# A change to a kernel

A Trainium2 kernel in Tile. Each change is traced through the code before it is run; then its result is given, and at the end why.

## The inputs

From the reference program:

~~~python
D_MODEL = 1024
BATCH = 1
SEQ = 512
DEPTH = 2
CTX_LEN = 256
GRID_W = 64
HEAD_DIM = 64
A_HEADS = 8
A_KV_HEADS = 2
A_WINDOW = 128
A_BLOCK = 128
B_HEADS = 8
NA_KH = 8
NA_KW = 16
NA_QCOLS = 16
NA_BAND = 32
C_HEADS = 4
C_DK = 128
C_DV = 128
D_HEADS = 4
D_DK = 64
D_DV = 128
D_GATE_RANK = 16
D_GATE_NORM = 16.0
CHUNK = 32
N_BRANCH = 4
D_FF = 4 * D_MODEL
ROPE_BASE = 10000.0
EPS = 1e-6
NEG_INF = -1e30
A_QW = A_HEADS * HEAD_DIM
A_KVW = A_KV_HEADS * HEAD_DIM
B_W = B_HEADS * HEAD_DIM
C_KW = C_HEADS * C_DK
C_VW = C_HEADS * C_DV
D_KW = D_HEADS * D_DK
D_VW = D_HEADS * D_DV
BRANCH_W = 512
IN_NAMES = ('a_q', 'a_k', 'a_v', 'b_q', 'b_k', 'b_v', 'c_q', 'c_f_fwd', 'c_f_bwd', 'c_i', 'c_g',
            'd_q', 'd_k', 'd_v', 'd_gk_fwd', 'd_gk_bwd', 'd_g', 'merge')
IN_SIZES = (A_QW, A_KVW, A_KVW, B_W, B_W, B_W, C_KW, C_KW, C_KW, C_VW, C_VW,
            D_KW, D_KW, D_VW, D_GATE_RANK, D_GATE_RANK, D_VW, N_BRANCH * D_MODEL)
IN_WIDTH = sum(IN_SIZES)
def setup_inputs(seed: int = 0) -> dict:
    key = jax.random.key(seed)
    ks = jax.random.split(key, 20)
    f32 = jnp.float32
    def nrm(k, shape, s):
        return jax.random.normal(k, shape, f32) * s
    return {
        'x': nrm(ks[0], (BATCH, SEQ, D_MODEL), 1.0),
        'c': nrm(ks[1], (BATCH, D_MODEL), 1.0),
        'ctx': nrm(ks[2], (BATCH, CTX_LEN, D_MODEL), 1.0),
        'c_ctx': nrm(ks[3], (D_MODEL,), 1.0),
        'w_mod': nrm(ks[4], (DEPTH, D_MODEL, 6 * D_MODEL), 0.5 * D_MODEL ** -0.5),
        'b_mod': nrm(ks[5], (DEPTH, 6 * D_MODEL), 0.02),
        'norm_gains': 1.0 + nrm(ks[6], (DEPTH, 4, D_MODEL), 0.1),
        'w_in': nrm(ks[7], (DEPTH, D_MODEL, IN_WIDTH), D_MODEL ** -0.5),
        'a_sink': nrm(ks[8], (DEPTH, A_HEADS), 0.5),
        'b_rel_bias': nrm(ks[9], (DEPTH, B_HEADS, 2 * NA_KH - 1, 2 * NA_KW - 1), 0.5),
        'c_lower_bounds': nrm(ks[10], (DEPTH, C_KW), 0.1),
        'c_norm': 1.0 + nrm(ks[11], (DEPTH, C_DV), 0.1),
        'd_gate_up': nrm(ks[12], (DEPTH, 2, D_GATE_RANK, D_KW), D_GATE_RANK ** -0.5),
        'd_gate_bias': nrm(ks[13], (DEPTH, 2, D_KW), 0.1),
        'd_norm': 1.0 + nrm(ks[14], (DEPTH, D_DV), 0.1),
        'w_branch': nrm(ks[15], (DEPTH, N_BRANCH, BRANCH_W, D_MODEL), BRANCH_W ** -0.5),
        'w_out': nrm(ks[16], (DEPTH, D_MODEL, D_MODEL), D_MODEL ** -0.5),
        'w_ff1': nrm(ks[17], (DEPTH, D_MODEL, D_FF), D_MODEL ** -0.5),
        'w_ff2': nrm(ks[18], (DEPTH, D_FF, D_MODEL), D_FF ** -0.5),
    }
def setup_inputs(seed=0):
    import zlib
    import numpy as np
    out = dict(_drawn_inputs(seed))
    spreads = {}
    factors = {'a_sink': 8.0, 'b_rel_bias': 4.307, 'c_lower_bounds': 8.0, 'd_gate_bias': 4.201}
    for name, (base, spread) in spreads.items():
        noise = np.random.default_rng([zlib.crc32(name.encode()), seed]).standard_normal(out[name].shape)
        drawn = base * np.exp(spread * noise) if base else spread * noise
        out[name] = __import__('jax').numpy.asarray(drawn.astype(out[name].dtype))
    for name, factor in factors.items():
        out[name] = (out[name] * factor).astype(out[name].dtype)
    return out
~~~

## The kernel

This version passes the check below. Parts that the changes do not touch are left out, as marked.

~~~python
from contextlib import ExitStack
import numpy as np
import concourse.bass as bass
import concourse.tile as tile
from concourse import mybir
F32 = mybir.dt.float32
F32R = mybir.dt.float32r
BF16 = mybir.dt.bfloat16
U8 = mybir.dt.uint8
AF = mybir.ActivationFunctionType
ALU = mybir.AluOpType
AX = mybir.AxisListType
D = 1024
NLAT = 512
NTOK = 768
DEPTH = 2
FF = 4096
EPS = 1e-6
NEG = -1e30
_SIZES = dict(a_q=512, a_k=128, a_v=128, b_q=512, b_k=512, b_v=512, c_q=512, c_ff=512, c_fb=512, c_i=512,
              c_g=512, d_q=256, d_k=256, d_v=512, gk_f=16, gk_b=16, d_g=512, merge=4096)
_OFF = {}
# ... lines 23 to 26 left out
HALVES = ((0, 384), (384, 384))
LAT = ((0, 512),)
def run_all(gen):
    for _ in gen:
        pass
class Weights:
    NR, NH = 2, 3
    def __init__(self, b, wp, n):
        self.b, self.wp, self.n = b, wp, n
        self.specs = []
        self.pos = self.nsplit = self.ndma = self.freed = 0
        self.raw, self.parts = {}, {}
        self.pool_share = 0.0
        self.credit = 0.0
        self.extra = 0
        self.hold = False
    def dma(self):
        i = self.ndma
        if self.hold:
            t = self.b.u("wr")[:, :1024]
        else:
            t = self.b.w.tile([128, 1024], F32, tag="wr", name=f"wr{i}")
        self.b.nc.sync.dma_start(t, self.wp[i])
        self.raw[i] = t
        self.ndma += 1
    def split(self):
# ... lines 53 to 61 left out
        else:
            hi = self.b.w.tile([128, 1024], F32R, tag="wh", name=f"wh{i}")
            lo = self.b.w.tile([128, 1024], F32R, tag="wl", name=f"wl{i}")
        nc.scalar.activation(hi, raw, AF.Copy)
        self.credit += self.pool_share
        if self.credit >= 1.0:
            self.credit -= 1.0
            nc.gpsimd.tensor_tensor(lo, raw, hi.bitcast(F32), op=ALU.subtract)
        else:
            nc.vector.tensor_tensor(lo, raw, hi.bitcast(F32), op=ALU.subtract)
        self.parts[i] = (hi, lo)
        self.nsplit += 1
        while not self.hold and self.ndma < min(self.n, self.nsplit + self.NR):
            self.dma()
    def fill(self):
        while not self.hold and self.nsplit < self.n and self.nsplit - self.freed < self.NH:
            self.split()
    def more(self):
        if self.nsplit < self.n:
            self.extra = -1
            self.split()
            self.extra = 0
    def next(self, spec):
        i = self.pos
        self.specs.append(spec)
        self.pos += 1
        if self.nsplit <= i:
            self.split()
        self.fill()
        return self.parts.pop(i)
    def done(self, n=1):
        self.freed += n
class Builder:
    def __init__(self, tc, a, np_pieces):
        self.tc, self.nc, self.a = tc, tc.nc, a
        self.np_pieces = np_pieces
        self.uid = 0
        self.side = []
        self.bank = 0
    def nm(self, s):
        self.uid += 1
        return f"{s}_{self.uid}"
    def u(self, name, dt=F32):
        return self.p.tile([128, 1536], dt, tag="u", name=self.nm(name))
    def v(self, name, dt=F32):
        return self.p.tile([128, 1024], dt, tag="v", name=self.nm(name))
    def small(self, shape, name, dt=F32):
        return self.sm.tile(shape, dt, tag="sm", name=self.nm(name))
    def t5(self, name):
        return self.p.tile([128, 512], F32, tag="t", name=self.nm(name))
    def psd(self, name="pd"):
        return self.pd.tile([128, 512], F32, tag="d", name=self.nm(name))
    def pss(self, name="ps"):
        return self.psS.tile([128, 1024], F32, tag="S", name=self.nm(name))
    def psq(self, name="pq"):
        return self.pq.tile([128, 512], F32, tag="q", name=self.nm(name))
    def step(self, n=1):
        for _ in range(n):
            while self.side:
                try:
                    next(self.side[0])
                    break
                except StopIteration:
                    self.side.pop(0)
    def drain(self, left=0):
        while len(self.side) > left:
            run_all(self.side.pop(0))
    def finish(self, gen):
        while gen in self.side:
            run_all(self.side.pop(0))
    def load(self, name, shape, src, after=None):
        t = self.cp.tile(shape, F32, name=name)
        if after is not None:
            self.nc.gpsimd.tensor_copy(t[(slice(None),) + (slice(0, 1),) * (len(shape) - 1)].rearrange(
                "p a b -> p (a b)") if len(shape) == 3 else t[:, 0:1], after)
        (self.nc.gpsimd if after is None else self.nc.sync).dma_start(t, src)
        return t
    def consts_first(self):
        nc, a, cp = self.nc, self.a, self.cp
        self.ident = self.load("ident", [128, 128], a["ident"])
        self.ngT = self.load("ngT", [128, 4, 8], a["ngT"])
        self.bmod = self.load("bmod", [128, 2, 6, 8], a["bmod"])
        self.gbias = self.load("gbias", [128, 2, 4], a["gbias"])
        self.mhalf = cp.tile([128, 8], F32, name="mhalf")
        nc.gpsimd.memset(self.mhalf, -0.5)
        self.ones = cp.tile([128, 128], F32, name="ones")
        nc.gpsimd.memset(self.ones, 1.0)
    def consts(self):
        nc, a, cp, load = self.nc, self.a, self.cp, self.load
        after = self.mods[:, 1, 7, 0:1]
        self.gain = load("gain", [128, 4], a["gain"], after)
        lm = self.v("lmask")
        nc.gpsimd.tensor_copy(lm[:, 0:1], after)
        nc.sync.dma_start(lm.rearrange("p (b t) -> p b t", b=8), a["lmask"])
        self.lmask = cp.tile([128, 8, 128], U8, name="lmask8")
        nc.vector.tensor_copy(self.lmask, lm.rearrange("p (b t) -> p b t", b=8))
        self.clb = load("clb", [128, 2, 4], a["clb"], after)
        self.sink = load("sink", [128, 2, 8], a["sink"].partition_broadcast(128), after)
        self.nsink = cp.tile([128, 2, 8], F32, name="nsink")
        nc.gpsimd.tensor_scalar(self.nsink, self.sink, -1.0, None, op0=ALU.mult)
        am = self.t5("amask")
        nc.gpsimd.tensor_copy(am[:, 0:1], after)
        nc.sync.dma_start(am[:, :256], a["amask"])
        self.amask = cp.tile([128, 256], BF16, name="amaskb")
        self.identb = cp.tile([128, 128], BF16, name="identb")
        nc.vector.tensor_copy(self.amask, am[:, :256])
        nc.vector.tensor_copy(self.identb, self.ident)
        lb = cp.tile([128, 6, 4], F32, name="lb")
        c0, c1 = self.clb[:, 0, :], self.clb[:, 1, :]
        nc.vector.tensor_tensor(lb[:, 0], c0, c1, op=ALU.max)
        nc.vector.tensor_tensor(lb[:, 1], c0, lb[:, 0], op=ALU.subtract)
        nc.vector.tensor_tensor(lb[:, 2], c1, lb[:, 0], op=ALU.subtract)
        nc.scalar.activation(lb[:, 1:3], lb[:, 1:3], AF.Exp)
        nc.vector.tensor_tensor(lb[:, 0], lb[:, 1], lb[:, 2], op=ALU.add)
        nc.vector.reciprocal(lb[:, 0], lb[:, 0])
        nc.vector.tensor_tensor(lb[:, 1], lb[:, 1], lb[:, 0], op=ALU.mult)
        nc.vector.tensor_tensor(lb[:, 2], lb[:, 2], lb[:, 0], op=ALU.mult)
        nc.vector.tensor_tensor(lb[:, 3], lb[:, 1], lb[:, 2], op=ALU.add)
        nc.vector.tensor_tensor(lb[:, 4], lb[:, 3], lb[:, 1], op=ALU.subtract)
        nc.vector.tensor_scalar(lb[:, 5], lb[:, 4], -1.0, 1.0, op0=ALU.mult, op1=ALU.add)
        self.lb, self.omlb = lb[:, 4], lb[:, 5]
    def mod_dot(self, t, cb, dst, junk):
        nc = self.nc
        for w, c in enumerate(cb):
            nc.vector.scalar_tensor_tensor(junk, t, 1.0, c, op0=ALU.mult, op1=ALU.mult, accum_out=dst[:, w:w + 1])
    def mod_end(self, l, g, nw, mods, k=slice(None)):
        nc = self.nc
        d = mods[:, g, k, :nw]
        n = d.shape[1]
        if g in (1, 4):
            i = 2 * l + (g == 4)
            ng, n1 = (t[:, i, k, None].to_broadcast([128, n, nw]) for t in (self.ngT, self.n1))
            nc.vector.tensor_tensor(d, d, ng, op=ALU.mult)
            nc.vector.tensor_tensor(d, d, n1, op=ALU.add)
        else:
            nc.vector.tensor_tensor(d, d, self.bmod[:, l, g, k, None].to_broadcast([128, n, nw]), op=ALU.add)
    def wmT(self, l, g, k):
        t = self.w.tile([128, 1024], F32, tag="wr", name=self.nm("wm"))
        self.nc.sync.dma_start(t, self.a["wmT"][l * 4 + (0, 1, None, 2, 3)[g], k])
        return t
    def mod_feature(self, groups, mods):
# ... lines 203 to 210 left out
        for i, (l, g, nw, k) in enumerate(jobs):
            if i + 1 < len(jobs):
                ts.append(self.wmT(*jobs[i + 1][:2], jobs[i + 1][3]))
            self.mod_dot(ts.pop(0), cb[:nw], mods[:, g, k], junk)
            if k == 7:
                self.mod_end(l, g, nw, mods)
            yield
    def mod_gate(self, l, g, nw, out):
# ... lines 219 to 222 left out
        for w in range(nw):
            nc.gpsimd.memset(acc[w], 0.0)
            nc.sync.dma_start(acc[w][0:1, :], self.a["b_mod"][l:l + 1, g * 1024:(g + 1) * 1024])
        def piece(k):
            t = self.w.tile([128, 1024], F32, tag="wr", name=self.nm("wm"))
            nc.sync.dma_start(t, self.a["wmg"][l, g // 3, k])
            return t
        ts = [piece(0)]
        yield
        for k in range(8):
            if k < 7:
                ts.append(piece(k + 1))
            t = ts.pop(0)
            for w in range(nw):
# ... lines 237 to 240 left out
        for w in range(nw):
            ps = self.pss("gv")
            for h in range(2):
                nc.tensor.matmul(ps[:, h * 512:(h + 1) * 512], self.ones, acc[w][:, h * 512:(h + 1) * 512],
                                 start=True, stop=True)
            t = self.v("gvec")
            nc.vector.tensor_tensor(t, ps, ng, op=ALU.mult)
            out.append(t)
        yield
    def start(self):
        nc, cp, a = self.nc, self.cp, self.a
        cb = [self.v("cb") for _ in range(2)]
        nc.sync.dma_start(cb[0], a["crow"][0].partition_broadcast(128))
        wm = [self.wmT(0, 0, 0)]
        nc.sync.dma_start(cb[1], a["crow"][1].partition_broadcast(128))
        wm.append(self.wmT(0, 1, 0))
        cvec = cp.tile([128, 8, 2], F32, name="cvec")
        nc.scalar.dma_start(cvec, a["cvec"])
# ... lines 259 to 263 left out
        self.sc = cp.tile([128, 8, 2], F32, name="csilu")
        nc.scalar.activation(self.sc, cvec, AF.Sigmoid)
        nc.gpsimd.tensor_tensor(self.sc, self.sc, cvec, op=ALU.mult)
        self.n1 = cp.tile([128, 4, 8], F32, name="n1")
        for l in range(2):
            for i, g in enumerate((1, 4)):
                n1 = self.n1[:, 2 * l + i]
                nc.gpsimd.tensor_scalar(n1, self.bmod[:, l, g], 1.0, 1.0, op0=ALU.mult, op1=ALU.add)
                nc.gpsimd.tensor_tensor(n1, n1, self.ngT[:, 2 * l + i], op=ALU.mult)
        junk = self.v("mj")
        src = self.x_src(0, 0)
        xs = []
        for t in range(6):
            xt = self.u("xt")[:, :1024]
            nc.sync.dma_start(xt, src[t])
            xs.append(xt)
            if t < 2:
                wm.extend(self.wmT(0, g, t + 1) for g in range(2) if len(wm) < 4)
        ss = self.small([128, 8], "ss")
        hT = self.hT = self.new_hT()
        def mod(k):
            for g in range(2):
                self.mod_dot(wm.pop(0), cb, self.mods[:, g, k], junk)
                self.mod_end(0, g, 2, self.mods, slice(k, k + 1))
        def norm():
            for t, xt in enumerate(xs):
                jk = self.t5("sq")
                for h in range(2):
                    nc.scalar.activation(jk, xt[:, h * 512:(h + 1) * 512], AF.Square, accum_out=ss2[:, 2 * t + h:2 * t + h + 1])
                nc.gpsimd.tensor_tensor(ss[:, t:t + 1], ss2[:, 2 * t:2 * t + 1], ss2[:, 2 * t + 1:2 * t + 2], op=ALU.add)
                r = self.rstd(ss[:, t:t + 1], 1, 1.0 / D, nc.gpsimd)
                if t % 2:
                    nc.vector.tensor_scalar(xt, xt, r, None, op0=ALU.mult)
                else:
                    nc.scalar.activation(xt, xt, AF.Identity, scale=r)
# ... lines 299 to 301 left out
        def first(k):
# ... lines 303 to 309 left out
            for t, xt in enumerate(xs):
                nc.tensor.transpose(px[:, t * 128:(t + 1) * 128], xt[:, k * 128:(k + 1) * 128], self.ident)
            hs = []
            for w, (t0, t1) in enumerate(((0, NLAT), (NLAT, NTOK))):
                h = self.t5("h0")[:, :t1 - t0]
                nc.scalar.activation(h, px[:, t0:t1], AF.Identity, scale=self.mods[:, 1, k, w:w + 1],
                                     bias=self.mods[:, 0, k, w:w + 1])
                hs.append((h, hT[0][:, k, t0:t1], hT[1][:, k, t0:t1]))
            for h, hi, lo in hs:
                nc.scalar.activation(hi, h, AF.Copy)
                (nc.vector if k in (0, 7) else nc.gpsimd).tensor_tensor(lo, h, hi.bitcast(F32), op=ALU.subtract)
            if k == 7:
                for w in range(2):
# ... lines 323 to 325 left out
    def rstd(self, ss, n, scale, eng=None):
        nc = self.nc
        r = self.small([128, 8], "rstd")
        (eng or nc.vector).tensor_scalar(r[:, :n], ss, scale, EPS, op0=ALU.mult, op1=ALU.add)
        nc.gpsimd.tensor_tensor(r[:, :n], r[:, :n], self.mhalf[:, :n], op=ALU.pow)
        return r[:, :n]
    def norm_h(self, x, t, hT, sc, sh, urgent):
# ... lines 333 to 339 left out
        ps = self.pss("xT")
        for k in range(8):
            nc.tensor.transpose(ps[:, k * 128:(k + 1) * 128], xn[:, k * 128:(k + 1) * 128], self.ident)
        h = xn
        for k in range(8):
# ... lines 345 to 351 left out
        hi, lo = hT[0][:, :, t * 128:(t + 1) * 128], hT[1][:, :, t * 128:(t + 1) * 128]
        nc.scalar.activation(hi, h3, AF.Copy)
        for x in range(2):
            (nc.vector if urgent or x else nc.gpsimd).tensor_tensor(lo[:, x::2], h3[:, x::2], hi[:, x::2].bitcast(F32),
                                                                    op=ALU.subtract)
        yield
    def new_hT(self):
        return (self.hp.tile([128, 8, NTOK], F32R, tag="hh", name=self.nm("hTh")),
                self.hp.tile([128, 8, NTOK], F32R, tag="hl", name=self.nm("hTl")))
    def mm3(self, ps, whi, wlo, hhi, hlo, nk, M, t0, n, brk=True):
        nc = self.nc
        tot = 3 * nk
        i = 0
        for w, h in ((whi, hlo), (wlo, hhi), (whi, hhi)):
            for k in range(nk):
                nc.tensor.matmul(ps[:M, :n], w(k)[:, :M], h(k, t0, n), start=(i == 0), stop=(i == tot - 1))
                i += 1
                if brk and i == tot // 2:
                    yield
    def proj(self, l, *items):
        W = self.W
        hh, hl = self.hT
        ws = {}
        for r in range(max(len(it[1]) for it in items)):
            for i, (cols, halves, evac, M) in enumerate(items):
                if r >= len(halves):
                    continue
                if r == 0:
                    ws[i] = [w.rearrange("p (k c) -> p k c", k=8) for w in W.next(("in", l, tuple(cols)))]
# ... lines 381 to 389 left out
    def proj_first(self, l, *items):
        nc, W = self.nc, self.W
        hh, hl = self.hT
        W.hold, W.pool_share = True, 0.5
        ws = [[w.rearrange("p (k c) -> p k c", k=8) for w in W.next(("in", l, tuple(it[0])))] for it in items]
        ps2 = self.pss("pd2")
        ps = [self.psd(), self.psd(), self.psd(), ps2[:, :512], ps2[:, 512:], self.psq()]
        jobs = [(i, t0, n) for i, it in enumerate(items) for t0, n in it[1]]
        self.first(0)
        for k in range(8):
            if k < 7:
                self.first(k + 1)
            for (i, t0, n), p in zip(jobs, ps):
                M = items[i][3]
                for x, (w_, h_) in enumerate(((0, hl), (1, hh), (0, hh))):
                    nc.tensor.matmul(p[:M, :n], ws[i][w_][:, k, :M], h_[:, k, t0:t0 + n],
                                     start=(k == 0 and x == 0), stop=(k == 7 and x == 2))
            yield
        for (i, t0, n), p in zip(jobs, ps):
# ... lines 409 to 412 left out
    def ev_copy(self, dst, scale=1.0):
        def f(ps, t0, n):
            self.nc.scalar.activation(dst[:, t0:t0 + n], ps[:, :n], AF.Copy, scale=scale)
        return f
    def ev_silu(self, dst):
        def f(ps, t0, n):
            self.nc.scalar.activation(dst[:, t0:t0 + n], ps[:, :n], AF.Sigmoid)
            self.nc.vector.tensor_tensor(dst[:, t0:t0 + n], dst[:, t0:t0 + n], ps[:, :n], op=ALU.mult)
        return f
    def ev_perm(self, dst, scale=1.0):
        def f(ps, t0, n):
            nl = min(n, NLAT - t0)
            o = dst[:, :NLAT].rearrange("p (c r) -> p r c", r=8)[:, t0 // 64:(t0 + nl) // 64, :]
            self.nc.scalar.activation(o, ps[:, :nl].rearrange("p (r c) -> p r c", c=64), AF.Copy, scale=scale)
            if nl < n:
                self.nc.scalar.activation(dst[:, NLAT:NLAT + n - nl], ps[:, nl:n], AF.Copy, scale=scale)
        return f
    @staticmethod
    def comb_ap(t, b, blk0, nblk, off=0):
        n = nblk * 128 // (2 * b)
        return bass.AP(t.tensor, t.offset + blk0 * 128, [t.ap[0], (2 * b, n), (NTOK + b, 2), (1, b)])
    def decay_ap(self, pt, pn, b, first, n):
        if first == "q":
            off, xs = 1, pn - 1
        else:
            off, xs = pn + 1, -(pn + 1)
        return bass.AP(pt.tensor, pt.offset + off, [pt.ap[0], (2, n), (xs, 2), (0, b)])
    def rec(self, l, R, ys):
        nc = self.nc
        nout = 6 if l == 0 else 4
        n = nout * 128
        KR, F, q, ksum, heads = R["KR"], R["F"], R["q"], R["ksum"], R["heads"]
        QP = self.u("QP")
        QP3 = QP.rearrange("p (x t) -> p x t", x=2)
        KR3 = KR.rearrange("p (x t) -> p x t", x=2)
        F3 = F.rearrange("p (x t) -> p x t", x=2)
        nc.vector.tensor_tensor(QP3[:, :, :n], F3[:, :, :n], q[:, None, :n].to_broadcast([128, 2, n]), op=ALU.mult)
        for r0, dk, zs in heads:
            ps = self.pss("vT")
            for t in range(6):
                nc.tensor.transpose(ps[:, t * 128:(t + 1) * 128], zs[:, t * 128:(t + 1) * 128], self.ident)
            nc.scalar.activation(zs[:, :NTOK], ps[:, :NTOK], AF.Copy)
        yield
        PT = self.u("PT")
        ptoff = 0
        pt, pn = F, NTOK
        AT = [self.v("AT") for _ in heads]
        for lev in range(8):
            b = 1 << (lev - 1) if lev else 0
            pss = []
            if lev:
                KC = self.v("KC")
                nc.scalar.activation(
                    bass.AP(KC.tensor, KC.offset, [KC.ap[0], (2 * b, n // (2 * b)), (b, 2), (1, b)]),
                    self.comb_ap(KR, b, 0, nout), AF.Copy)
            for hi_, (r0, dk, zs) in enumerate(heads):
                ps = self.pss("lev")
                pss.append(ps)
                for blk in range(nout):
                    c = slice(blk * 128, (blk + 1) * 128)
                    if lev == 0:
                        lhs, rhs = ksum[r0:r0 + dk, c], q[r0:r0 + dk, c]
                    else:
                        lhs = KC[r0:r0 + dk, c]
                        rhs = self.comb_ap(QP[r0:r0 + dk], b, blk, 1)
                    nc.tensor.matmul(ps[:, c], lhs, rhs, start=True, stop=True)
            if lev:
                qa, ka = self.comb_ap(QP, b, 0, nout), self.comb_ap(KR, b, 0, 6)
                nc.gpsimd.tensor_tensor(ka, ka, self.decay_ap(pt, pn, b, "k", 6 * 64 // b), op=ALU.mult)
                nc.vector.tensor_tensor(qa, qa, self.decay_ap(pt, pn, b, "q", nout * 64 // b), op=ALU.mult)
                h = pn // 2
                nxt = PT[:, ptoff:ptoff + 2 * h]
                src = pt[:, :2 * pn].rearrange("p (x m e) -> p x m e", x=2, e=2)
                nc.vector.tensor_tensor(nxt.rearrange("p (x m) -> p x m", x=2), src[:, :, :, 0], src[:, :, :, 1],
                                        op=ALU.mult)
                pt, pn = nxt, h
                ptoff += 2 * h
            for at, ps in zip(AT, pss):
                if lev == 0:
                    nc.scalar.activation(at[:, :n], ps[:, :n], AF.Copy)
                else:
                    nc.vector.copy_predicated(
                        at[:, :n].rearrange("p (k t) -> p k t", k=nout),
                        self.lmask[:, lev, None, :].to_broadcast([128, nout, 128]),
                        ps[:, :n].rearrange("p (k t) -> p k t", k=nout))
            yield
        seqs = ((4, 5, 0, 1, 2, 3), (5, 4, 3, 2, 1, 0))
        ST = self.u("ST")
        ST4 = ST.rearrange("p (x j v) -> p x j v", x=2, j=6)
        for x in range(2):
            sq = seqs[x]
            ps = self.pss("kT")
            for j in range(5):
                nc.tensor.transpose(ps[:, j * 128:(j + 1) * 128], KR3[:, x, sq[j] * 128:(sq[j] + 1) * 128], self.ident)
            KT = self.v("KT")
            nc.scalar.activation(KT[:, :640], ps[:, :640], AF.Copy)
            yield
            us = self.pss("U")
            for r0, dk, zs in heads:
                for j in range(5):
                    nc.tensor.matmul(us[r0:r0 + dk, j * 128:(j + 1) * 128], KT[:, j * 128 + r0:j * 128 + r0 + dk],
                                     zs[:, sq[j] * 128:(sq[j] + 1) * 128], start=True, stop=True)
            nc.vector.tensor_copy(ST4[:, x, 1], us[:, :128])
            for j in range(1, 5):
                c = (1 - x) * 6 + sq[j]
                nc.vector.scalar_tensor_tensor(ST4[:, x, j + 1], ST4[:, x, j], pt[:, c:c + 1],
                                               us[:, j * 128:(j + 1) * 128], op0=ALU.mult, op1=ALU.add)
            yield
        for hh, (r0, dk, zs) in enumerate(heads):
            ps = self.pss("o")
            rows = slice(r0, r0 + dk)
            for blk in range(nout):
                c = slice(blk * 128, (blk + 1) * 128)
                mm = [(AT[hh][:, c], zs[:, c])]
                for x in range(2):
                    j = seqs[x].index(blk)
                    if j:
                        mm.append((QP3[rows, 1 - x, c], ST4[rows, x, j]))
                for i, (lhs, rhs) in enumerate(mm):
                    nc.tensor.matmul(ps[:, c], lhs, rhs, start=(i == 0), stop=(i == len(mm) - 1))
            yield
            sq_ = self.v("osq")
# ... lines 535 to 544 left out
            pt2 = self.pss("oT")
            for blk in range(nout):
                c = slice(blk * 128, (blk + 1) * 128)
                nc.tensor.transpose(pt2[:, c], on[:, c], self.ident)
            nc.vector.scalar_tensor_tensor(ys[hh][:, :n], pt2[:, :n], R["gain"], zs[:, NTOK:NTOK + n],
                                           op0=ALU.mult, op1=ALU.mult)
            yield
    def halves(self, l, ctx):
        return HALVES if (l == 0 or ctx) else LAT
    def cols(self, name, c0, n=128):
        o = _OFF[name] + c0
        return range(o, o + n)
    def d_gates(self, l, first):
        nc = self.nc
        z = self.u("zgk")
        gup = z[:, NTOK:NTOK + 256]
        nc.sync.dma_start(gup[:48], self.a["gup"][l])
        cols = list(self.cols("gk_f", 0, 16)) + [-1] * 16 + list(self.cols("gk_b", 0, 16)) + [-1] * 80
        def ev(ps, t0, n):
            nc.scalar.activation(z[:48, t0:t0 + n], ps[:48, :n], AF.Copy)
        yield from (self.proj if l else self.proj_first)(l, (cols, HALVES, ev, 48), *first)
        self.dF = [self.u(f"F{p}") for p in range(2)]
        self.side.append(self.d_decays(l, z, self.dF))
    def d_decays(self, l, z, Fs):
        nc = self.nc
        gup = z[:, NTOK:NTOK + 256]
        tmp = [self.u(f"Fe{p}") for p in range(2)]
        for p in range(2):
            for x in range(2):
                j = 1 - x
                for t0, n in HALVES:
                    ps = self.psd()
                    nc.tensor.matmul(ps[:, :n], gup[32 * j:32 * j + 16, p * 128:(p + 1) * 128],
                                     z[32 * j:32 * j + 16, t0:t0 + n], start=True, stop=True)
                    nc.scalar.activation(Fs[p][:, x * NTOK + t0:x * NTOK + t0 + n], ps[:, :n], AF.Identity,
                                         bias=self.gbias[:, l, j * 2 + p:j * 2 + p + 1])
# ... lines 581 to 585 left out
        for p in range(2):
            nc.scalar.activation(tmp[p], tmp[p], AF.Ln, bias=1.0)
            nc.vector.scalar_tensor_tensor(Fs[p], Fs[p], 0.0, tmp[p], op0=ALU.min, op1=ALU.subtract)
        for p in range(2):
            nc.scalar.activation(Fs[p], Fs[p], AF.Exp, scale=1.0 / 16)
        yield
    def d_pair(self, l, p, ys):
        nc = self.nc
        KR, qk = self.u("KR"), self.u("qk")
        q, ksum = qk[:, :NTOK], qk[:, NTOK:]
        zs = [self.u(f"zs{i}") for i in range(2)]
        def ev_k(ps, t0, n):
            nc.scalar.activation(KR[:, t0:t0 + n], ps[:, :n], AF.Copy)
            nc.vector.tensor_copy(KR[:, NTOK + t0:NTOK + t0 + n], KR[:, t0:t0 + n])
            nc.scalar.activation(ksum[:, t0:t0 + n], ps[:, :n], AF.Copy, scale=2.0)
        few = self.halves(l, False)
        if l:
# ... lines 603 to 605 left out
        for i in range(2):
            items.append((self.cols("d_v", (2 * p + i) * 128), HALVES, self.ev_copy(zs[i]), 128))
        nf = 2
        if p == 0:
# ... lines 610 to 614 left out
        for it in items[nf:]:
# ... lines 616 to 619 left out
        R = dict(KR=KR, F=self.dF[p], q=q, ksum=ksum, heads=[(0, 64, zs[0]), (64, 64, zs[1])],
                 gain=self.gain[:, l * 2 + 1:l * 2 + 2])
        self.side.append(self.rec(l, R, ys))
    def c_head(self, l, h, ys):
        nc = self.nc
        KR, F, qk, zs = self.u("KR"), self.u("F"), self.u("qk"), self.u("zs")
        q, ksum = qk[:, :NTOK], qk[:, NTOK:]
        lb, om = self.lb[:, h:h + 1], self.omlb[:, h:h + 1]
        def ev_f(fx, kx):
            def f(ps, t0, n):
                fd = F[:, fx * NTOK + t0:fx * NTOK + t0 + n]
                kd = KR[:, kx * NTOK + t0:kx * NTOK + t0 + n]
                nc.scalar.activation(fd, ps[:, :n], AF.Sigmoid)
                nc.scalar.activation(kd, ps[:, :n], AF.Sigmoid, scale=-1.0)
                if l:
                    nc.vector.tensor_scalar(fd, fd, om, lb, op0=ALU.mult, op1=ALU.add)
                    nc.vector.tensor_scalar(kd, kd, om, None, op0=ALU.mult)
            return f
        yield from self.proj(l, (self.cols("c_ff", h * 128), HALVES, ev_f(1, 0), 128))
        yield from self.proj(l, (self.cols("c_fb", h * 128), HALVES, ev_f(0, 1), 128))
        nq = NTOK if l == 0 else NLAT
        nc.gpsimd.tensor_tensor(ksum[:, :nq], KR[:, :nq], KR[:, NTOK:NTOK + nq], op=ALU.add)
        yield from self.proj(l, (self.cols("c_i", h * 128), HALVES, self.ev_copy(zs), 128))
        yield from self.proj(l, (self.cols("c_q", h * 128), self.halves(l, False), self.ev_silu(q), 128))
        yield from self.proj(l, (self.cols("c_g", h * 128), self.halves(l, False), self.ev_silu(zs[:, NTOK:]), 128))
        R = dict(KR=KR, F=F, q=q, ksum=ksum, heads=[(0, 128, zs)], gain=self.gain[:, l * 2:l * 2 + 1])
        self.side.append(self.rec(l, R, ys))
    def rope_block(self, z, rope):
        nc = self.nc
        t = self.t5("rs")
        nc.vector.stream_shuffle(t, z[:, :NLAT], [(i + 16) % 32 for i in range(32)])
        nc.gpsimd.tensor_tensor(t, t, rope[:, 512:], op=ALU.mult)
        nc.vector.tensor_tensor(z[:, :NLAT], z[:, :NLAT], rope[:, :512], op=ALU.mult)
        nc.vector.tensor_tensor(z[:, :NLAT], z[:, :NLAT], t, op=ALU.add)
    def parts(self, src, kh, kl, h, sl, dst=None):
        nc = self.nc
        rows = slice(64 * h, 64 * h + 64)
        hi, lo = (t[rows, sl] if dst is None else dst(t, h) for t in (kh, kl))
        nc.scalar.activation(hi, src[rows], AF.Copy)
        nc.vector.tensor_tensor(lo, src[rows], hi.bitcast(F32), op=ALU.subtract)
    def dup(self, kh, kl):
        for h in range(2):
            a, b = slice(64 * h, 64 * h + 64), slice(64 - 64 * h, 128 - 64 * h)
            c = slice(h * NTOK, (h + 1) * NTOK)
            for t in (kl, kh):
                self.nc.gpsimd.dma_start(t[b, c], t[a, c])
    def a_proj(self, l, ys):
        nc = self.nc
# ... lines 668 to 679 left out
        for i in range(4):
# ... lines 681 to 683 left out
            self.rope_block(q, rope)
        self.side.append(self.a_att(l, qs, kh, kl, v, self.u("avs", F32R), ys))
    def softmax_tail(self, P, nb, ev):
        nc = self.nc
        pt = self.pss("pT")
        for j in range(nb):
            nc.tensor.transpose(pt[:, j * 128:(j + 1) * 128], P[:, j * 128:(j + 1) * 128], self.ident)
        PTs = self.v("PT")
        h = (nb // 2) * 128
        nc.vector.tensor_copy(PTs[:, :h], pt[:, :h])
        nc.scalar.activation(PTs[:, h:nb * 128], pt[:, h:nb * 128], AF.Copy)
        return PTs
    def split_tr(self, P, nb):
        nc = self.nc
        n = nb * 128
        pt = self.pss("pT")
        for j in range(nb):
            nc.tensor.transpose(pt[:, j * 128:(j + 1) * 128], P[:, j * 128:(j + 1) * 128], self.ident)
        hi = self.v("PTh", F32R)
        lo = self.w.tile([128, 1024], F32R, tag="wr", name=self.nm("PTl"))
        nc.scalar.activation(hi[:, :n], pt[:, :n], AF.Copy)
        nc.vector.tensor_tensor(lo[:, :n], pt[:, :n], hi[:, :n].bitcast(F32), op=ALU.subtract)
        return hi, lo
    def a_att(self, l, qs, kh, kl, v, vs, ys):
        nc = self.nc
        ps = self.pss("avT")
        for t in range(6):
            nc.tensor.transpose(ps[:, t * 128:(t + 1) * 128], v[:, t * 128:(t + 1) * 128], self.ident)
        nc.scalar.activation(vs[:, :NTOK], ps[:, :NTOK], AF.Copy)
        nc.vector.tensor_tensor(vs[:, NTOK:], ps[:, :NTOK], vs[:, :NTOK].bitcast(F32), op=ALU.subtract)
        yield
        units = []
        for i in range(4):
            for h in range(8):
                units.append((i, h))
        if l == 0:
            for i in (4, 5):
                for h in range(0, 8):
                    units.append((i, h))
        state, stacks, O = {}, {}, {}
        def stack(i, g):
            S = self.p.tile([128, 512], F32R, tag="t", name=self.nm("aq"))
            a, b = slice(64 * g, 64 * g + 64), slice(64 - 64 * g, 128 - 64 * g)
            c = slice(i * 128, (i + 1) * 128)
            for x in range(2):
                S3 = S[:, x * 256:(x + 1) * 256].rearrange("p (i t) -> p i t", i=2)
                nc.scalar.activation(S3[a], qs[x][a, :, c], AF.Copy)
                nc.gpsimd.tensor_tensor(S3[b], qs[x][a, :, c], S3[a].bitcast(F32), op=ALU.subtract)
            stacks[(i, g)] = S
        def qk(i, h):
# ... lines 734 to 744 left out
            else:
                a, b = max(i - 1, 0), min(i + 1, 3)
                kb = list(range(a, b + 1)) + [4, 5]
                edges = [((kk - a) * 128, s_) for s_, kk in ((0, i - 1), (1, i + 1)) if 0 <= kk < 4]
                parts = [(slice(g * NTOK + a * 128, g * NTOK + (b + 1) * 128), 0, edges), (ctx, 512, [])]
            for sl, o, edges in parts:
                n = sl.stop - sl.start
                nc.tensor.matmul(ps[:, o:o + n], qa, kl[:, sl], start=True, stop=False)
                for e, s_ in edges:
                    nc.tensor.matmul(ps[:, o + e:o + e + 128], self.identb, self.amask[:, s_ * 128:(s_ + 1) * 128],
                                     start=False, stop=False)
                nc.tensor.matmul(ps[:, o:o + n], qa, kh[:, sl], start=False, stop=True)
            n = len(kb) * 128
            P = self.v("aP")
            nsk = self.nsink[:, l, h:h + 1]
            if n == 640:
                views = [(ps[:, :384], P[:, :384]), (ps[:, 512:768], P[:, 384:640])]
                for x, (sv, _) in enumerate(views):
                    nc.vector.tensor_reduce(sm[:, 4 + x:5 + x], sv, op=ALU.max, axis=AX.X, negate=True)
                nc.vector.scalar_tensor_tensor(nm, sm[:, 4:5], nsk, sm[:, 5:6], op0=ALU.min, op1=ALU.min)
            else:
                sv = ps[:, :256] if n == 256 else ps.rearrange("p (x c) -> p x c", x=2)[:, :, :256]
                pv_ = P[:, :n] if n == 256 else P[:, :n].rearrange("p (x c) -> p x c", x=2)
                views = [(sv, pv_)]
                nc.vector.tensor_reduce(nm, sv, op=ALU.max, axis=AX.X if n == 256 else AX.XY, negate=True)
                nc.vector.tensor_scalar(nm, nm, nsk, None, op0=ALU.min)
            for x, (sv, pv_) in enumerate(views):
                nc.scalar.activation(pv_, sv, AF.Exp, bias=nm, accum_out=sm[:, 2 + x:3 + x])
# ... lines 773 to 778 left out
        def tr(i, h):
            P, kb = state[(i, h)]
            state[(i, h)] = (self.split_tr(P, len(kb)), kb)
        def pv(i, h):
# ... lines 783 to 788 left out
            for x, (a, b) in enumerate(((0, 1), (1, 0), (0, 0))):
                for j, kk in enumerate(kb):
                    c = a * NTOK + kk * 128 + g * 64
                    nc.tensor.matmul(o, vs[:, c:c + 64], pts[b][:, j * 128:(j + 1) * 128],
                                     start=(x == 0 and j == 0), stop=(x == 2 and j == n - 1))
            if h % 4 == 3:
                for e in range(2):
# ... lines 796 to 799 left out
                    else:
                        nc.scalar.activation(dst, src, AF.Copy)
        n = len(units)
        for s in range(n + 2):
# ... lines 804 to 811 left out
    VOFF = (0, 64, 128, 192, 256, 320, 384, 512, 640)
    WIN = (0, 64, 192, 256)
    def b_proj(self, l, p, ys):
# ... lines 815 to 817 left out
        def split(f):
            def ev(ps, t0, n):
                nl = min(n, NLAT - t0)
                def lat(t, h, r):
                    d = t[64 * r:64 * r + 64, h * NTOK:h * NTOK + NLAT].rearrange("p (c r) -> p r c", r=8)
                    return d[:, t0 // 64:(t0 + nl) // 64, :]
                f(ps[:, :nl].rearrange("p (r c) -> p r c", c=64), lat)
                if nl < n:
                    f(ps[:, nl:n], lambda t, h, r: t[64 * r:64 * r + 64, h * NTOK + NLAT:(h + 1) * NTOK])
            return ev
        def ev_k(src, dst):
            for h in range(2):
                self.parts(src, kh, kl, h, None, lambda t, r: dst(t, h, r))
        def ev_q(src, dst):
            for h in range(2):
                rows = slice(64 * h, 64 * h + 64)
                hi = dst(S, h, h)
                nc.scalar.activation(hi, src[rows], AF.Copy, scale=0.125)
                nc.vector.scalar_tensor_tensor(dst(S, h, 1 - h), src[rows], 0.125, hi.bitcast(F32),
                                               op0=ALU.mult, op1=ALU.subtract)
        yield from self.proj(l, (self.cols("b_v", p * 128), HALVES, self.ev_perm(z), 128))
        yield from self.proj(l, (self.cols("b_k", p * 128), HALVES, split(ev_k), 128))
        self.dup(kh, kl)
        yield from self.proj(l, (self.cols("b_q", p * 128), self.halves(l, False), split(ev_q), 128))
        self.side.append(self.b_att(l, p, S, kh, kl, z, ys[p]))
    def b_att(self, l, p, S, kh, kl, z, y):
        nc = self.nc
        tab = self.u("btab")
        nc.sync.dma_start(tab.rearrange("p (h c) -> p h c", h=2), self.a["btab"][l, p])
        V, VL = self.u("bV", F32R), self.u("bVl", F32R)
        for c0, cnt in ((0, 5), (5, 4)):
            ps = self.pss("bvT")
            for i in range(cnt):
                o = self.VOFF[c0 + i]
                nc.tensor.transpose(ps[:, i * 128:(i + 1) * 128], z[:, o:o + 128], self.ident)
            c, n = slice(c0 * 128, (c0 + cnt) * 128), cnt * 128
            nc.scalar.activation(V[:, c], ps[:, :n], AF.Copy)
            nc.vector.tensor_tensor(VL[:, c], ps[:, :n], V[:, c].bitcast(F32), op=ALU.subtract)
        yield
        nm = self.small([128, 12], "bnm")
# ... lines 858 to 861 left out
        O = {}
        def qk(h, jj):
            o = h * NTOK
            ps = self.pss("bS")
            P = self.v("bP")
            ctx = slice(o + NLAT, o + NTOK)
            w = 256 if jj == 2 else 512
            for i in range(2):
# ... lines 870 to 872 left out
                for x, sl in enumerate(keys):
                    c = slice(i * 512 + x * 256, i * 512 + x * 256 + 256)
                    nc.tensor.matmul(ps[:, c], qa, kl[:, sl], start=True, stop=False)
                    nc.tensor.matmul(ps[:, c], qa, kh[:, sl], start=False, stop=True)
            if jj < 2:
                loc = ps.rearrange("p (i c) -> p i c", i=2)[:, :, :256]
                tb = tab[:, h * NTOK + jj * 256:h * NTOK + jj * 256 + 512].rearrange("p (i c) -> p i c", i=2)
                nc.vector.tensor_tensor(loc, loc, tb, op=ALU.add)
            v3 = ps.rearrange("p (i c) -> p i c", i=2)[:, :, :w]
            nc.vector.tensor_reduce(nm3[:, 2 * jj:2 * jj + 2, h], v3, op=ALU.max, axis=AX.X, negate=True)
            for i in range(2):
                j = 2 * jj + i
# ... lines 885 to 891 left out
        def tr(h, jj):
            P, nb = st[(h, jj)]
            st[(h, jj)] = (self.split_tr(P, 2 * nb), nb)
        def pv(h, jj):
# ... lines 896 to 898 left out
            for i in range(2):
# ... lines 900 to 905 left out
                for x, (v, b) in enumerate(((V, 1), (VL, 0), (V, 0))):
                    for kb in range(nb):
                        c = vt[kb] * 128 + h * 64
                        nc.tensor.matmul(o, v[:, c:c + 64], pts[b][:, (i * nb + kb) * 128:(i * nb + kb + 1) * 128],
                                         start=(x == 0 and kb == 0), stop=(x == 2 and kb == nb - 1))
            if h == 0:
                return
            for e in range(2):
# ... lines 914 to 916 left out
                else:
                    d = d[:, :NLAT].rearrange("p (r c) -> p c r", c=64)[:, jj * 32:(jj + 1) * 32, :]
                    src = src.rearrange("p (c r) -> p c r", r=8)
                nc.scalar.activation(d, src, AF.Copy)
        n = len(units)
        for s in range(n + 2):
# ... lines 923 to 930 left out
    def split_y(self, ys, n, scale=None):
        nc = self.nc
        out = []
        for y in ys:
            t = self.u("ysp", F32R)
            nc.scalar.activation(t[:, :n], y[:, :n], AF.Copy)
            nc.vector.tensor_tensor(t[:, NTOK:NTOK + n], y[:, :n], t[:, :n].bitcast(F32), op=ALU.subtract)
            out.append(t)
        return out
    def gate(self, l, j, n, dst):
        nc, W = self.nc, self.W
        hh, hl = self.hT
        gh, gl = W.next(("in", l, tuple(self.cols("merge", j * D + n * 128))))
        gh, gl = (w.rearrange("p (k c) -> p k c", k=8) for w in (gh, gl))
        for i, (t0, m) in enumerate(self.halves(l, False)):
            ps = self.psd()
            yield from self.mm3(ps, lambda k: gh[:, k], lambda k: gl[:, k],
                                lambda k, t, c: hh[:, k, t:t + c], lambda k, t, c: hl[:, k, t:t + c], 8, 128, t0, m)
            nc.scalar.activation(dst(i, t0, m), ps[:, :m], AF.Tanh, scale=0.5)
            yield
        W.done()
    def branch(self, l, j, n, ys, acc, tiles, brs, last):
# ... lines 953 to 958 left out
        for (t0, m), t in zip(self.halves(l, False), tiles):
# ... lines 960 to 966 left out
            else:
                nc.vector.scalar_tensor_tensor(t[:, :m], t[:, :m], 1.0, ps[:, :m], op0=ALU.add, op1=ALU.mult)
                nc.gpsimd.tensor_tensor(a, a, t[:, :m], op=ALU.add)
            yield
        if e == 1:
# ... lines 972 to 974 left out
    def merge(self, l, j, ys, acc):
        brs = {}
        for n in range(8):
            tiles = []
            def dst(i, t0, m):
                tiles.append(self.t5("gate"))
                return tiles[-1][:, :m]
            yield from self.gate(l, j, n, dst)
            yield from self.branch(l, j, n, ys, acc, tiles, brs, None)
    def gates(self, l, j, rate):
        g = [self.u("gates") for _ in range(4)]
        g = [g[i // 2][:, (i % 2) * NTOK:(i % 2 + 1) * NTOK] for i in range(8)]
        for i in range(8):
            self.go(self.gate(l, j, i, lambda x, t0, m: g[i][:, t0:t0 + m]), rate)
        return g
    def branches(self, l, j, ys, acc, gates, last, rate):
        brs = {}
        for i in range(8):
            tiles = [gates[i][:, t0:t0 + m] for t0, m in self.halves(l, False)]
            self.go(self.branch(l, j, i, ys, acc, tiles, brs, last), rate)
    def go(self, gen, rate=1):
        c = 0.0
        for _ in gen:
            c += rate
            while c >= 1:
                self.step()
                c -= 1
    def layer(self, l):
# ... lines 1003 to 1032 left out
        if l == 0:
            self.side.append(self.mod_feature([(0, 3, 2), (0, 4, 2)], self.mods))
        self.branches(l, 0, ysa, acc, gates, None, 1)
        self.drain()
# ... lines 1037 to 1044 left out
        def last(i):
            t = self.u("accsp", F32R)
            nc.scalar.activation(t[:, :n], acc[i][:, :n], AF.Copy, scale=0.5)
            nc.vector.scalar_tensor_tensor(t[:, NTOK:NTOK + n], acc[i][:, :n], 0.5, t[:, :n].bitcast(F32),
                                           op0=ALU.mult, op1=ALU.subtract)
            accsp.append(t)
        G = []
# ... lines 1052 to 1058 left out
    def x_src(self, l, stage):
        a = self.a
        if l == 0 and stage == 0:
            return [a["x"][t * 128:(t + 1) * 128, :] for t in range(4)] + \
                   [a["ctx"][t * 128:(t + 1) * 128, :] for t in range(2)]
        t_ = self.xdram[l * 2 + stage - 1]
        return [t_[t * 128:(t + 1) * 128, :] for t in range(6)]
# ... lines 1066 to 1127 left out
        for t0, m in halves:
# ... lines 1129 to 1145 left out
    def mlp(self, l, ntile):
# ... lines 1147 to 1149 left out
        NB = FF // 128
        src, dst = self.x_src(l, 1), (self.x_src(1, 0) if l == 0 else None)
        ss = self.small([128, 12], "mss")
        G = []
        groups = [(2 * i, 2) for i in range(NB // 2 - 2)] + [(NB - 4, 4)]
        gts = {}
        def up(lo, n, halves=self.halves(l, False)):
            for i in range(lo, lo + n):
                gts.update((yield from self.ff1(l, [i], halves)))
        def up_first(n):
            gts.update((yield from self.ff1(l, range(n), HALVES if l == 0 else ((0, 256), (256, 256)))))
# ... lines 1161 to 1219 left out
    def build(self):
        tc, nc, a = self.tc, self.nc, self.a
        with ExitStack() as es:
            def pool(name, bufs, **kw):
                return es.enter_context(tc.tile_pool(name=name, bufs=bufs, **kw))
            PS = dict(space=bass.MemoryType.PSUM)
            self.pd = pool("pd", 3, **PS)
            self.psS = pool("psS", 2, **PS)
            self.pq = pool("pq", 1, **PS)
            self.cp = pool("cp", 1)
            self.hp = pool("hp", 1)
            self.w = Pools(es, tc, dict(wr=4, wh=3, wl=3))
            self.sm = pool("sm", 16)
            dr = pool("dr", 1, space=bass.MemoryType.DRAM)
            self.xdram = [dr.tile([NTOK, D], F32, name=f"xd{i}") for i in range(3)]
            self.p = Pools(es, tc, dict(u=15, v=4, t=4))
            self.W = Weights(self, a["wp"], self.np_pieces)
            self.mods = self.cp.tile([128, 6, 8, 2], F32, name="mods0")
            self.mods1 = self.cp.tile([128, 6, 8, 2], F32, name="mods1")
            self.cdram = dr.tile([2, D], F32, name="cdram")
            self.start()
            for l in range(DEPTH):
                self.layer(l)
            assert self.W.pos == self.W.n, (self.W.pos, self.W.n)
class Pools:
    def __init__(self, es, tc, bufs):
        self.pools = {k: es.enter_context(tc.tile_pool(name="p" + k, bufs=n)) for k, n in bufs.items()}
    def tile(self, shape, dt, tag, name):
        return self.pools[tag].tile(shape, dt, tag=tag, name=name)
# ... lines 1249 to 1288 left out
    for lev in range(1, 8):
# ... lines 1290 to 1321 left out
def _arrays(inp, specs):
    g = np.asarray
    A = dict(_consts())
# ... lines 1325 to 1347 left out
_SHAPES = dict(x=(512, 1024), ctx=(256, 1024), cvec=(128, 8, 2), b_mod=(2, 6144), norm_gains=(2, 4, 1024),
# ... lines 1349 to 1352 left out
N_PIECES = 342
RA, RB = (1.5, 1.9), 1.5
def _program():
    import concourse.bacc as bacc
    nc = bacc.Bacc("TRN2", target_bir_lowering=False, num_devices=1)
    a = {}
    for k, s in dict(_SHAPES, wp=(N_PIECES, 128, 1024)).items():
        a[k] = nc.dram_tensor("in_" + k, s, F32, kind="ExternalInput").ap()
    a["out"] = nc.dram_tensor("out_x", (NLAT, D), F32, kind="ExternalOutput").ap()
    with tile.TileContext(nc) as tc:
        b = Builder(tc, a, N_PIECES)
        b.build()
    return nc, b.W.specs
def kernel(**inputs):
    from concourse.bass_utils import run_bass_kernel_spmd
    inp = {k: np.asarray(v) for k, v in inputs.items()}
    nc, specs = _program()
    arrays = {"in_" + k: v for k, v in _arrays(inp, specs).items()}
    r = run_bass_kernel_spmd(nc, [arrays], core_ids=[0])
    return np.asarray(r.results[0]["out_x"]).reshape(1, NLAT, D)
~~~

## The check

Each version is built for the chip and then run in the instruction-level simulator with its race detector on. The run must end, and the outputs must be finite and agree with the reference within bounds. A version can fail by a data race, a semaphore race, a deadlock, NaN or inf, wrong values, a read of memory that it has not written, or a refusal by the build. The simulator fills memory that was never written with NaN and refuses most reads of bytes that still belong to an earlier tile. Tile gives a tile its slot at its first write; tiles of one tag take their slots in the order in which the code first writes them, while other ready work may be reordered; a deadlock over slots is found when the kernel is built.

## Change 1, to the kernel above

~~~diff
--- before.py
+++ after.py
@@ -144,8 +144,9 @@
         self.gbias = self.load("gbias", [128, 2, 4], a["gbias"])
         self.mhalf = cp.tile([128, 8], F32, name="mhalf")
         nc.gpsimd.memset(self.mhalf, -0.5)
-        self.ones = cp.tile([128, 128], F32, name="ones")
-        nc.gpsimd.memset(self.ones, 1.0)
+        self.onesr = cp.tile([128, 128], F32R, name="ones")
+        nc.gpsimd.memset(self.onesr, 1.0)
+        self.ones = self.onesr.bitcast(F32)
     def consts(self):
         nc, a, cp, load = self.nc, self.a, self.cp, self.load
         after = self.mods[:, 1, 7, 0:1]
@@ -457,10 +458,23 @@
         ptoff = 0
         pt, pn = F, NTOK
         AT = [self.v("AT") for _ in heads]
+        prs = []
+        for lev in range(2):
+            if lev:
+                m = n // 2
+                a = bass.AP(KR.tensor, KR.offset + NTOK + 1, [KR.ap[0], (2, m), (-NTOK - 1, 2)])
+                b = bass.AP(QP.tensor, QP.offset, [QP.ap[0], (2, m), (NTOK + 1, 2)])
+                nc.gpsimd.tensor_tensor(ksum[:, :n].rearrange("p (m i) -> p m i", i=2), a, b, op=ALU.mult)
+            else:
+                nc.gpsimd.tensor_tensor(ksum[:, :n], ksum[:, :n], q[:, :n], op=ALU.mult)
+            pr = self.u("pr", F32R)
+            nc.scalar.activation(pr[:, :n], ksum[:, :n], AF.Copy)
+            nc.vector.tensor_tensor(pr[:, NTOK:NTOK + n], ksum[:, :n], pr[:, :n].bitcast(F32), op=ALU.subtract)
+            prs.append(pr)
         for lev in range(8):
             b = 1 << (lev - 1) if lev else 0
             pss = []
-            if lev:
+            if lev > 1:
                 KC = self.v("KC")
                 nc.scalar.activation(
                     bass.AP(KC.tensor, KC.offset, [KC.ap[0], (2 * b, n // (2 * b)), (b, 2), (1, b)]),
@@ -468,14 +482,18 @@
             for hi_, (r0, dk, zs) in enumerate(heads):
                 ps = self.pss("lev")
                 pss.append(ps)
+                if lev < 2:
+                    for t0 in range(0, n, 512):
+                        m = min(512, n - t0)
+                        for x in (1, 0):
+                            nc.tensor.matmul(ps[:, t0:t0 + m], self.onesr[r0:r0 + dk],
+                                             prs[lev][r0:r0 + dk, x * NTOK + t0:x * NTOK + t0 + m],
+                                             start=(x == 1), stop=(x == 0))
+                    continue
                 for blk in range(nout):
                     c = slice(blk * 128, (blk + 1) * 128)
-                    if lev == 0:
-                        lhs, rhs = ksum[r0:r0 + dk, c], q[r0:r0 + dk, c]
-                    else:
-                        lhs = KC[r0:r0 + dk, c]
-                        rhs = self.comb_ap(QP[r0:r0 + dk], b, blk, 1)
-                    nc.tensor.matmul(ps[:, c], lhs, rhs, start=True, stop=True)
+                    nc.tensor.matmul(ps[:, c], KC[r0:r0 + dk, c], self.comb_ap(QP[r0:r0 + dk], b, blk, 1),
+                                     start=True, stop=True)
             if lev:
                 qa, ka = self.comb_ap(QP, b, 0, nout), self.comb_ap(KR, b, 0, 6)
                 nc.gpsimd.tensor_tensor(ka, ka, self.decay_ap(pt, pn, b, "k", 6 * 64 // b), op=ALU.mult)
~~~

### Trace

1. Hunks, in order.
 - `consts_first`: `ones` becomes a bitcast F32 view of a new F32R tile `onesr`, [128,128] in pool `cp`, filled by a Pool memset.
 - `rec`, before the level loop: two products go into `ksum[:, :n]`; each is split into a `pr` tile (tag `u`, F32R, high part at 0, low part at NTOK).
 - `rec`, `KC`: it is now made only for `lev > 1` (tag `v`).
 - `rec`, matmuls: levels 0 and 1 use `onesr` as stationary and `prs[lev]` as moving operand, in 512-column pieces into `ps` (tag `S`, two banks). Levels 2 to 7 keep the old form, and the decay update stays under `if lev:`.

2. Who writes `onesr` and `ones`? `nc.gpsimd.memset(self.onesr, 1.0)` writes all 128x128 elements in SBUF, which GpSimd may write. 1.0 survives any rounding. `self.ones` views the same bytes, so the `mod_gate` matmul gets 1.0 in F32. Tiles already take `.bitcast(F32)`, as in `hi.bitcast(F32)`. Size is unchanged: 512 bytes per partition. Whether a memset accepts an F32R output is a builder question; the Trainium skill does not say. GpSimd does write F32R outputs in `tensor_tensor(lo, ...)`, so the dtype itself is known to that engine. This stays a residual risk.

3. Is level 0 still right? Before, `ps[s,t]` was the dot product of `ksum[:,s]` and `q[:,t]` within a block. Now all rows s of column t hold the sum over d of `ksum[d,t]*q[d,t]`. These agree at s = t only. `at` receives the whole of level 0, then `copy_predicated` overwrites by `lmask` for levels 1 to 7. With b = 1, 2, ..., 64, every off-diagonal pair in a 128 block differs first at one of seven levels. The old off-diagonal values from level 0 also lacked decay, so the old algorithm needed those masks to cover them all. The mask construction is left out, but that need is not new. Diagonal correct.

4. Is level 1 right? Old stationary column s comes from `comb_ap(KR, 1, ...)`: even s = 2m reads KR at 2m; odd s = 2m+1 reads NTOK+1+2m. The old moving column t comes from QP by the same map. The wanted entry for t = 2m is s = 2m+1: KR[NTOK+1+2m] times QP[2m]. New `a` has offset NTOK+1 and steps (2,m),(-NTOK-1,2): for i = 0 it gives NTOK+1+2m, and for i = 1 it gives 2m. New `b` gives 2m and then NTOK+1+2m.
 - First trip, m = 0: t = 0 is KR[769]*QP[0]; t = 1 is KR[0]*QP[769].
 - Middle, m = 100: t = 200 is KR[969]*QP[200]; t = 201 is KR[200]*QP[969].
 - Last, n = 768, m = 383: t = 766 is KR[1535]*QP[766]; t = 767 is KR[766]*QP[1535], the last element of the row.
 Both pairings match. The partner entries are also the only ones at which level 1 had a meaning with b = 1.

5. Are KR and QP still in their original state when the level 1 product is taken? The product is traced before the loop. KR and QP are changed only by `tensor_tensor(ka, ka, ...)` and `tensor_tensor(qa, qa, ...)` under `if lev:`, first at lev = 1 after its matmuls. Old level 1 operands were thus unupdated too. The update now needs the Pool product to have read KR and QP; raw APs over `KR.tensor` are the form `comb_ap` already uses, and Tile tracks write-after-read through the tensor.

6. Does `ksum` get overwritten too early? The order is: Pool product 0, ScalarE copy into `pr`, VectorE subtract reading `ksum`, Pool product 1 overwriting `ksum`. That is a write after reads on two other engines, within one tile; Tile generates the waits. Product 0 is in place with matching indices. Product 1 reads KR and QP, not `ksum`. `q` occupies `qk[:, :NTOK]`, disjoint from `ksum`, and is not read after product 0. The Trainium skill's GPSIMD page warns about cores reading each other's partitions; here each operand stays in its own partition, so that hazard does not arise.

7. Are all read bytes of `pr` written? For l = 0, n = 768: writes 0..767 and 768..1535; reads x*768 + 0..511, then 512..767. For l = 1, n = 512: writes 0..511 and 768..1279; one read chunk, t0 = 0, m = 512, at x = 1 and x = 0. Covered exactly. For c heads r0 = 0, dk = 128; for d heads the rows are 0..63 and 64..127 in both `onesr` and `pr`, so the operand partitions agree.

8. PSUM: `ps` is [128,1024] F32, two banks. Pieces are 0..511 and 512..767, each in one bank. For each piece, x = 1 starts and x = 0 stops before the next piece starts, so no open group is cleared. The output covers 128 partitions because `onesr` has 128 columns. The Trainium skill's PSUM page limits an output to 512 fp32 columns, which 512 meets. The two d heads use row tiles 0 and 64 but separate `S` tiles, so they share no bank. Evacuation reads `ps[:, :n]`, all written.

9. Accuracy: hi plus lo carries the fp32 product to far below the check's likely scale, and multiplying by 1.0 adds no product error; the cross term is not needed because ones have no low part. Accumulation is fp32. Finite inputs remain finite.

10. Tag `v`: the level 1 `KC` goes away and AT remains first written at level 0. `for lev in range(8)` first makes `KC` at lev = 2, so pressure only falls. Name shadowing: `a`, `m`, `b` and `lev` are locals; `b` is reassigned at the loop head, and `n` is untouched.

11. Tag `u`, 15 slots: can the two `pr` tiles close a cycle? For a d pair, live at product 1 are KR, the pair's F, qk, two zs, QP, pr0 and pr1: 8. The old count at that point was 6. Late, with PT and ST, it is KR, two zs, QP, PT, ST: 6, as qk and F are gone. PT is first written in level 1 after the level 1 matmuls are traced, when pr0 and pr1 have no later reader; so PT and ST can take their slots without a circular wait. A cycle needs the surrounding tiles (`dF`, next head's four, ys, gates) to total above 7 at that moment. With the other `dF` and the next pair's four it is 13. The ys tiles and the interleaving in `layer` are left out, so the total cannot be formed; room is tighter by two early in `rec`.

12. Weighing: the arithmetic, indices, coverage and PSUM groups all close. The riskiest new access is the swapped AP over KR with step -NTOK-1, closed by `KR.offset + NTOK + 1` landing at 1535 and 766 on its last trip. Remaining doubts are `u` slots under the unseen `layer` (a build-time deadlock) and the F32R memset. Neither is shown to fail, so the forecast is a pass with moderate confidence.

Verdict before the run: it passes the check (chance of passing: 64 in 100).

### Result

The version was refused by the build.

~~~text
AssertionError: memset: ap has dtype dt.float32r, which MEMSET cannot write (the compiler back end fails NEFF generation with NCC_IXCG864, an ISA check); memset a float32 bitcast of the access pattern instead, ap.bitcast(dt.float32), which fills it with the constant's float32 bits (a float32r matmul truncates the low 12 mantissa bits of whatever the tile holds)
  line 1382, in _program: b.build()
  line 1258, in build: self.start()
  line 260, in start: self.consts_first()
  line 148, in consts_first: nc.gpsimd.memset(self.onesr, 1.0)
~~~

## Trying a fix

Step 2 left this open: the message refuses `nc.gpsimd.memset(self.onesr, 1.0)`, line 148 in `consts_first`, because MEMSET cannot write dt.float32r. The view `self.ones = self.onesr.bitcast(F32)` supplies the float32 output needed, once made before the memset. No other printed memset names an F32R tile.

~~~diff
--- before.py
+++ after.py
@@ -146,6 +146,6 @@
         nc.gpsimd.memset(self.mhalf, -0.5)
         self.onesr = cp.tile([128, 128], F32R, name="ones")
-        nc.gpsimd.memset(self.onesr, 1.0)
         self.ones = self.onesr.bitcast(F32)
+        nc.gpsimd.memset(self.ones, 1.0)
     def consts(self):
         nc, a, cp, load = self.nc, self.a, self.cp, self.load
~~~

The memset now has a float32 output over the same 128 by 128 elements. 1.0 has zero low mantissa bits, so the float32r matmul's truncation keeps it exact, and `mod_gate` still reads 1.0. No tile is added. The refusal came before `rec` was built, so it may hide a deadlock over the 15 `u` slots, where `pr` adds two early tiles, or a slip in the new access patterns. A pass is likelier. Chance of passing: 73 in 100.

The patched version passed the check.

The run confirms that a memset through the float32 view is accepted, and that the rest of the change passes with it, `pr` tiles and access patterns included; it was not run on a chip. The patch cures the fault: the tile stays F32R for the matmuls in `rec`, and only the memset's view differs. It adds no instruction and gives up no part of the change. No other printed memset needs mending.

## Why change 1 failed

The rule that decides the case comes from the build's message: a memset may not have a float32r output, and the dtype that counts is the one of the access pattern handed to the instruction, so a float32 view of the same bytes is legal. Before the change the memset wrote `self.ones` as an `F32` tile, which kept it legal.

On a chip. The build refuses this version, so no program exists and nothing reaches a chip.

The trace in hindsight. Step 2 went wrong. It asked the right question, "Whether a memset accepts an F32R output is a builder question", and then leaned on "GpSimd does write F32R outputs in `tensor_tensor(lo, ...)`". That shows what a `tensor_tensor` may write, not what a memset may write. Step 12 carried the point along as a doubt and forecast a pass. The printed code gave a warning: the other printed memsets write an `F32` tile (`mhalf`) or `acc[w]`, whose allocation is left out, and none visibly writes `F32R`, while the printed F32R tiles are filled by `activation`, `tensor_tensor`, `scalar_tensor_tensor` or, in `dup`, a DMA from other rows of the same tile.

Step 10 holds: `b` is an AP before the level loop, and the loop head rebinds it. Step 11's count of 6 before the change is right (KR, F, qk, two zs, QP). The patched version passes with the rest of the change unaltered, so the slot doubt over tag `u` did not come true.

To carry over. When a tile's dtype changes to float32r, check every instruction that writes it by its own kind: a memset is refused there although `tensor_tensor` and `activation` outputs of that dtype are accepted, and the cure that the message names is to write through a float32 view.
